# A change to a kernel

A Trainium2 kernel in Tile for eight cores. Each change is traced through the code before it is run; then its result is given, and at the end why.

## The inputs

From the reference program:

~~~python
D_MODEL = 1024
BATCH = 1
SEQ = 1024
DEPTH = 1
N_MEM = 256
D_MIX = D_MODEL
CHUNK = 128
GM_GROUPS = 4
GM_WIDTH = D_MIX // 2
GM_DIM = GM_WIDTH // GM_GROUPS
SB_WIDTH = D_MIX - GM_WIDTH
SB_HEADS = 8
SB_HEAD_DIM = SB_WIDTH // SB_HEADS
Q_BLOCK = 128
IN_COLS = 2 * GM_WIDTH + 3 * SB_WIDTH
X_HEADS = 4
X_HEAD_DIM = D_MODEL // X_HEADS
D_FF = 4 * D_MODEL
EPS = 1e-6
kernel_name = "hybrid_gmlp_stickbreaking_memxattn_block"
_drawn_inputs = setup_float32
def setup_float32(seed: int = 0) -> dict:
    key = jax.random.key(0)
    ks = jax.random.split(key, 20)
    f32 = jnp.float32
    def nrm(k, shape, scale):
        return jax.random.normal(k, shape, f32) * scale
    def gain(k, shape):
        return 1.0 + 0.02 * jax.random.normal(k, shape, f32)
    L = DEPTH
    return {
        "x": jax.random.normal(ks[0], (BATCH, SEQ, D_MODEL), f32),
        "mem": jax.random.normal(ks[1], (BATCH, N_MEM, D_MODEL), f32),
        "norm_mix_g": gain(ks[2], (L, D_MODEL)),
        "w_in": nrm(ks[3], (L, D_MODEL, IN_COLS), D_MODEL ** -0.5),
        "gm_v_norm_g": gain(ks[4], (L, GM_WIDTH)),
        "w_spatial": nrm(ks[5], (L, GM_GROUPS, CHUNK, CHUNK), 0.5 * CHUNK ** -0.5),
        "b_spatial": 1.0 + 0.01 * jax.random.normal(ks[6], (L, GM_GROUPS, CHUNK), f32),
        "head_norm_g": gain(ks[7], (L, D_MIX)),
        "w_out": nrm(ks[8], (L, D_MIX, D_MODEL), D_MIX ** -0.5),
        "norm_cross_g": gain(ks[9], (L, D_MODEL)),
        "norm_mem_g": gain(ks[10], (L, D_MODEL)),
        "w_cq": nrm(ks[11], (L, D_MODEL, D_MODEL), D_MODEL ** -0.5),
        "w_ckv": nrm(ks[12], (L, D_MODEL, 2 * D_MODEL), D_MODEL ** -0.5),
        "w_co": nrm(ks[13], (L, D_MODEL, D_MODEL), D_MODEL ** -0.5),
        "norm_ffn_g": gain(ks[14], (L, D_MODEL)),
        "w_ff1": nrm(ks[15], (L, D_MODEL, D_FF), D_MODEL ** -0.5),
        "w_ff2": nrm(ks[16], (L, D_FF, D_MODEL), D_FF ** -0.5),
        "norm_final_g": gain(ks[17], (D_MODEL,)),
    }
def setup_float32(seed=0):
    import zlib
    import numpy as np
    out = dict(_drawn_inputs(seed))
    spreads = {}
    factors = {'norm_mix_g': 3.179,
     'gm_v_norm_g': 8.0,
     'b_spatial': 8.0,
     'head_norm_g': 3.79,
     'norm_cross_g': 8.0,
     'norm_mem_g': 8.0,
     'norm_ffn_g': 3.796,
     'norm_final_g': 2.864}
    for name, (base, spread) in spreads.items():
        noise = np.random.default_rng([zlib.crc32(name.encode()), seed]).standard_normal(out[name].shape)
        drawn = base * np.exp(spread * noise) if base else spread * noise
        out[name] = __import__('jax').numpy.asarray(drawn.astype(out[name].dtype))
    for name, factor in factors.items():
        out[name] = (out[name] * factor).astype(out[name].dtype)
    return out
def setup_inputs():
    return {k: jnp.asarray(v).astype(jnp.bfloat16) for k, v in setup_float32(0).items()}
~~~

## The kernel

This version passes the check below.

~~~python
import concourse.bass as bass
from concourse import mybir
from concourse.libnrt import (
    PhysicalAddress,
    get_dma_mask_from_physical,
    logical_to_physical_core_id,
)
BF = mybir.dt.bfloat16
F32 = mybir.dt.float32
FH = mybir.dt.float16
ACT = mybir.ActivationFunctionType
ALU = mybir.AluOpType
AX = mybir.AxisListType
POOL = mybir.EngineType.Pool
EPS = 1e-6
NEG = -1.0e30
GELU_C = 0.044715
ORDER = (4, 1, 2, 3, 5, 6, 7)
GELU_S = 0.7978845608028654 * GELU_C
def input_shard_spec():
    return {
        "x": (None, ("core_a", "core_b", "hbm"), None),
        "mem": (None, "hbm", None),
        "w_cq": (None, None, ("core_a", "core_b")),
        "w_co": (None, ("core_a", "core_b"), None),
        "w_ff1": (None, None, "hbm"),
        "w_ff2": (None, "hbm", None),
    }
def _peer(arm, rank_of):
    me = arm.logical % 8
    to = rank_of(me)
    phys = logical_to_physical_core_id(
        arm.logical - me + to, arm.node_id_4 & 1, trn_type="TRN2"
    )
    pa = PhysicalAddress.from_phys(phys)
    return me, pa, get_dma_mask_from_physical(int(arm) % 128, phys)
def _lanes(arm, r):
    me = arm.logical % 8
    own = int(arm) % 128
    frm = logical_to_physical_core_id(
        arm.logical - me + r, arm.node_id_4 & 1, trn_type="TRN2"
    )
    return bin(get_dma_mask_from_physical(frm, own)).count("1")
def kernel(tc, ins, outs):
    nc = tc.nc
    P = 128
    out = outs[0]
    groups = [list(range(8))]
    pe, dve, act, pool, sp = nc.tensor, nc.vector, nc.scalar, nc.gpsimd, nc.sync
    pid_sp = sp.partition_id()
    ENG = {mybir.EngineType.PE, mybir.EngineType.Activation, mybir.EngineType.DVE, POOL}
    with (
        tc.sbuf_pool(name="keep", bufs=1) as kp,
        tc.sbuf_pool(name="rot", bufs=2) as rp,
        tc.sbuf_pool(name="big", bufs=4) as bp,
        tc.psum_pool(name="ps", bufs=4) as pp,
        tc.psum_pool(name="ps2", bufs=2) as pt,
        tc.psum_pool(name="ps1", bufs=2) as pa1,
        tc.manual_schedule(engines=ENG),
    ):
        def mmps(shape=(P, 512), name="mm"):
            return pp.tile(list(shape), F32, name=name, tag="mm")
        def tpps(name="tp", dt=BF):
            return pt.tile([P, 8, P], dt, name=name, tag="tp")
        def b2(name, dt=FH, shape=(P, 1024)):
            return rp.tile(list(shape), dt, name=name, tag="b2", bufs=7)
        def f2(name):
            return rp.tile([P, 512], F32, name=name, tag="f2", bufs=5)
        def junk(name):
            return rp.tile([P, 1024], BF, name=name, tag="junk", bufs=1)
        xall = bp.tile([P, 2, 8, 512], BF, name="xall", tag="big")
        w_gm = bp.tile([P, 8, 1024], BF, name="w_gm", tag="big")
        w_o = bp.tile([P, 8, 1024], BF, name="w_o", tag="big")
        rb_all = rp.tile([64, 8, P], F32, name="rb_all", tag="f4", bufs=2)
        r_all = kp.tile([P, 8, 1], F32, name="r_all")
        a2a_dst = kp.tile([P, 8, 64], FH, name="a2a_dst")
        m_all = rp.tile([P, 8, 8, P], FH, name="m_all", tag="mn", bufs=2)
        n_all = rp.tile([P, 8, 1024], FH, name="n_all", tag="mn", bufs=2)
        hp_t = kp.tile([P, 8, P], BF, name="hp_t")
        yp_t = kp.tile([P, 1024], BF, name="yp_t")
        xo = kp.tile([P, 1024], BF, name="xo")
        sp.dma_start(xo[:], ins["x"][0])
        mem_sb = b2("mem_sb", BF)
        act.dma_start(mem_sb[:], ins["mem"][0])
        vec_a = kp.tile([16, P], BF, name="vec_a")
        vec_b = kp.tile([32, P], BF, name="vec_b")
        for j, nm in enumerate(["norm_mix_g", "norm_mem_g"]):
            act.dma_start(vec_a[8 * j : 8 * j + 8, :], ins[nm][0].rearrange("(k p) -> k p", p=P))
        w_in = ins["w_in"][0].rearrange("(k p) c -> p k c", p=P)
        w_qkv = rp.tile([P, 8, 3, 64], BF, name="w_qkv", tag="f4", bufs=2)
        w_sb = w_in[:, :, 1024:2560].rearrange("p k (t c) -> p k t c", t=3)
        for t in range(3):
            sp.dma_start(w_qkv[:, :, t, :], w_sb[:, :, t, bass.ds(pid_sp * 64, 64)])
        pool.memset(vec_b[:], 0.0)
        for j, nm in enumerate(["head_norm_g", "norm_cross_g", "norm_ffn_g"]):
            sp.dma_start(vec_b[8 * j : 8 * j + 8, :], ins[nm][0].rearrange("(k p) -> k p", p=P))
        sp.dma_start(vec_b[24:28, :], ins["b_spatial"][0])
        def const(name, fill, op, val, dt=BF, sg=1):
            t = kp.tile([P, P], dt, name=name)
            pool.memset(t[:], val)
            pool.affine_select(
                out=t[:], in_=t[:], compare_op=op, fill=fill, base=0,
                pattern=[[-sg, P]], channel_multiplier=sg,
            )
            return t
        eps = kp.tile([P, 1], F32, name="eps")
        pool.memset(eps[:], EPS)
        warm = kp.tile([P, 1], F32, name="warm")
        act.activation(warm[:], eps[:], ACT.Sqrt)
        mhalf = kp.tile([P, 8], F32, name="mhalf")
        pool.memset(mhalf[:], -0.5)
        ident = const("ident", 1.0, ALU.not_equal, 0.0)
        ident16 = const("ident16", 1.0, ALU.not_equal, 0.0, FH)
        one64 = kp.tile([P, 64], F32, name="one64")
        pool.memset(one64[:], 1.0)
        cmask = const("cmask", 0.0, ALU.is_ge, NEG)
        negtri = const("negtri", 0.0, ALU.is_ge, -1.0)
        def rstd(dst, ss, n, on="pool", bias=EPS):
            t = rp.tile([P, dst.shape[-1]], F32, name="rstd_t", tag="rstd_t")
            if on == "act":
                act.activation(t[:], ss, ACT.Sqrt, scale=1.0 / n, bias=eps[:])
                dve.reciprocal(dst, t[:])
            else:
                dve.tensor_scalar(t[:], ss, 1.0 / n, bias, ALU.mult, ALU.add)
                pool.tensor_tensor(dst, t[:], mhalf[:, 0 : dst.shape[-1]], ALU.pow)
        zt = kp.tile([P, 512], FH, name="zt")
        pool.memset(zt[:], 0.0)
        def spin(n, tag="tp"):
            t = (pt if tag == "tp" else pa1).tile([P, 512], F32, name="spin", tag=tag)
            for _ in range(n):
                pe.matmul(t[:], ident16[:], zt[:], start=True, stop=True)
        def small(name, w=1):
            return kp.tile([P, w], F32, name=name)
        def gate(dst, src):
            pool.tensor_copy(dst, src)
        with tc.collective(
            replica_groups=groups,
            shared_outs=[xall[:], rb_all[:], r_all[:], a2a_dst[:], m_all[:], n_all[:], hp_t[:], yp_t[:]],
            sems=8,
        ) as cc:
            s_x0, s_x1, s_r, s_a2a, s_m, s_n, s_h, s_y = cc.sems
            ss, so_, ro = small("ss", 2), small("so_"), small("ro")
            xrT = kp.tile([P, 8, P], BF, name="xrT")
            xr_ps = tpps("xr_ps")
            for k in range(8):
                pe.transpose(xr_ps[:, k, :], xo[:, k * P : (k + 1) * P], ident[:])
            for hf in range(2):
                c = slice(hf * 512, hf * 512 + 512)
                ks = slice(4 * hf, 4 * hf + 4)
                act.copy(xrT[:, ks], xr_ps[:, ks])
                jb = rp.tile([P, 512], BF, name="junkb", tag="a", bufs=3)
                dve.scalar_tensor_tensor(
                    jb[:], xo[:, c], 1.0, xo[:, c], ALU.mult, ALU.mult, accum_out=ss[:, hf : hf + 1]
                )
                inc = cc.remote_dma_broadcast_einops(
                    xall[:, hf], xrT[:, ks].rearrange("p k t -> p (k t)"),
                    remote_sem=(s_x0, s_x1)[hf], repeat="R p f -> S p R f",
                )
                cc.wait_inc((s_x0, s_x1)[hf], inc, acquire=[xall[:, hf]])
            xv = xall[:].rearrange("p h r (k t) -> p h r k t", k=4)
            dve.tensor_tensor(so_[:], ss[:, 0:1], ss[:, 1:2], ALU.add)
            rstd(ro[:], so_[:], 1024, "act")
            gv_ps = tpps("gv_ps")
            pe.transpose(gv_ps[:, 0, 0:16], vec_a[:], ident[0:16, 0:16])
            gvec = kp.tile([P, 48], F32, name="gvec")
            act.copy(gvec[:, 0:16], gv_ps[:, 0, 0:16])
            g_mix, g_mem, g_head, g_cross, g_ffn = (gvec[:, 8 * j : 8 * j + 8] for j in range(5))
            b_sp = gvec[:, 40:44]
            spin(4, "av")
            sm, rm = small("sm"), small("rm")
            jm = junk("junkm")
            act.activation(jm[:], mem_sb[:], ACT.Square, accum_out=sm[:])
            dgr = kp.tile([P, P], F32, name="dgr")
            dve.tensor_scalar(dgr[:], ident[:], ro[:], None, ALU.mult)
            rb_ps = mmps(name="rb_ps")
            pe.matmul(rb_ps[0:64, 0:P], one64[:], dgr[:], start=True, stop=True)
            rb = kp.tile([64, P], F32, name="rb")
            act.copy(rb[:], rb_ps[0:64, 0:P])
            spin(1, "av")
            inc = cc.remote_dma_broadcast_einops(r_all[:], ro[:], remote_sem=s_r, repeat="R p f -> S p R f")
            inc += cc.remote_dma_broadcast_einops(rb_all[:], rb[:], remote_sem=s_r, repeat="R p f -> S p R f")
            cc.wait_inc(s_r, inc, acquire=[r_all[:], rb_all[:]])
            def gb(g, k0, n, w=P):
                return g[:, k0 : k0 + n].unsqueeze(2).to_broadcast([P, n, w])
            wg = kp.tile([P, 8, 192], FH, name="wg")
            wf = w_qkv[:].rearrange("p k t c -> p k (t c)")
            def wg_f(hf):
                ks = slice(4 * hf, 4 * hf + 4)
                dve.tensor_tensor(wg[:, ks], wf[:, ks], gb(g_mix, 4 * hf, 4, 192), ALU.mult)
            w_qk, w_v = wg[:, :, 0:128], wg[:, :, 128:192]
            xon = b2("xon")
            for hf in range(2):
                c = slice(hf * 512, hf * 512 + 512)
                dve.tensor_scalar(xon[:, c], xo[:, c], ro[:], None, ALU.mult)
            wg_f(0)
            xoT = kp.tile([P, 8, P], FH, name="xoT")
            def own_t():
                xo_ps = tpps("xo_ps", FH)
                for k in range(8):
                    pe.transpose(xo_ps[:, k, :], xon[:, k * P : (k + 1) * P], ident16[:])
                for k in range(8):
                    act.activation(xoT[:, k], xo_ps[:, k], ACT.Copy, scale=g_mix[:, k : k + 1])
            w_kv = rp.tile([P, 8, 512], BF, name="w_kv", tag="t8", bufs=1)
            ckv = ins["w_ckv"][0].rearrange("(k p) c -> p k c", p=P)
            hoff = (pid_sp // 2) * 256
            w_cq = kp.tile([P, 8, 256], BF, name="w_cq")
            w_co = kp.tile([P, 2, 1024], BF, name="w_co")
            wsp = kp.tile([P, 4, P], BF, name="wsp")
            gmg = kp.tile([P, 512], BF, name="gmg")
            gfin = kp.tile([P, 1024], BF, name="gfin")
            for d in (w_kv[0:1, 0, 0:1], w_kv[0:1, 0, 256:257], w_cq[0:1, 0, 0:1], w_gm[0:1, 0, 512:513],
                      w_gm[0:1, 0, 0:1], w_co[0:1, 0, 0:1], wsp[0:1, 0, 0:1], gmg[0:1, 0:1]):
                gate(d, rb[0:1, 0:1])
            sp.dma_start(w_kv[:, :, 0:256], ckv[:, :, bass.ds(hoff, 256)])
            sp.dma_start(w_cq[:], ins["w_cq"][0].rearrange("(k p) c -> p k c", p=P))
            sp.dma_start(w_gm[:, :, 512:1024], w_in[:, :, 512:1024])
            sp.dma_start(w_gm[:, :, 0:512], w_in[:, :, 0:512])
            sp.dma_start(wsp[:], ins["w_spatial"][0].rearrange("g t s -> t g s"))
            sp.dma_start(gmg[:], ins["gm_v_norm_g"][0].partition_broadcast(P))
            sp.dma_start(w_kv[:, :, 256:512], ckv[:, :, bass.ds(hoff + 1024, 256)])
            sp.dma_start(w_co[:], ins["w_co"][0].rearrange("(k p) c -> p k c", p=P))
            wo_r = ins["w_out"][0].rearrange("(k p) c -> p k c", p=P)
            for h in range(2):
                gate(w_o[0:1, 4 * h, 0:1], rb[0:1, 0:1])
                sp.dma_start(w_o[:, 4 * h : 4 * h + 4, :], wo_r[:, 4 * h : 4 * h + 4, :])
            rstd(rm[:], sm[:], 1024, "act")
            act.activation(warm[:], rm[:], ACT.Softplus)
            memn = b2("memn")
            dve.tensor_scalar(memn[:], mem_sb[:], rm[:], None, ALU.mult)
            wg_f(1)
            memT = b2("memT", FH, (P, 8, P))
            def mem_t():
                mt_ps = tpps("mt_ps", FH)
                for k in range(8):
                    pe.transpose(mt_ps[:, k, :], memn[:, k * P : (k + 1) * P], ident16[:])
                dve.tensor_tensor(memT[:], mt_ps[:], gb(g_mem, 0, 8), ALU.mult)
            def gv2_t():
                gv_ps = tpps("gv2_ps")
                pe.transpose(gv_ps[:, 1, 0:32], vec_b[:], ident[0:32, 0:32])
                act.copy(gvec[:, 16:48], gv_ps[:, 1, 0:32])
                act.activation(g_cross, g_cross, ACT.Copy, scale=1.0 / 16.0)
            own_t()
            spin(1, "av")
            mem_t()
            spin(1, "av")
            so, eps_s = small("so"), small("eps_s")
            so_b = kp.tile([P, 1], BF, name="so_b")
            dve.tensor_scalar(so_b[:], ro[:], 1.0, None, ALU.min)
            dve.tensor_copy(so[:], so_b[:])
            xs = b2("xs")
            dve.tensor_scalar(xs[:], xo[:], so[:], None, ALU.mult)
            dve.scalar_tensor_tensor(eps_s[:], so[:], EPS, so[:], ALU.mult, ALU.mult)
            dg = kp.tile([P, P], BF, name="dg")
            dve.tensor_scalar(dg[:], ident[:], so[:], None, ALU.mult)
            ones = kp.tile([P, 1], BF, name="ones")
            pool.memset(ones[:], 1.0)
            xsT = b2("xsT", FH, (P, 8, P))
            def xs_t():
                xs_ps = tpps("xs_ps", FH)
                for k in range(8):
                    pe.transpose(xs_ps[:, k, :], xs[:, k * P : (k + 1) * P], ident16[:])
                box["xs"] = xs_ps
            qT = kp.tile([P, 1024], FH, name="qT")
            kT = kp.tile([P, 1024], FH, name="kT")
            pool.memset(kT[64:128, :], -1.0)
            pool.memset(qT[64:128, :], 0.0)
            v_sb = kp.tile([P, 8, 64], FH, name="v_sb")
            qps = [mmps(name="qps0"), mmps(name="qps1")]
            vps = mmps(name="vps")
            def v_mm(hf, b0):
                for b in range(b0, b0 + 4):
                    for k in range(4 * hf, 4 * hf + 4):
                        pe.matmul(
                            vps[:, b * 64 : b * 64 + 64], xv[:, hf, b, k - 4 * hf, :], w_v[:, k, :],
                            start=k == 0 and b == 0, stop=k == 7, skip_group_check=True,
                        )
                if hf and b0:
                    dve.tensor_tensor(
                        v_sb[:], vps[:].rearrange("p (b d) -> p b d", b=8), r_all[:].to_broadcast([P, 8, 64]), ALU.mult
                    )
            for hf in range(2):
                for n in (1, 0):
                    for k4 in range(4):
                        k = 4 * hf + k4
                        pe.matmul(
                            qps[n][:].rearrange("p (r t) -> p r t", r=4), w_qk[:, k, :],
                            xv[:, hf, 4 * n : 4 * n + 4, k4, :], start=k == 0, stop=k == 7,
                        )
                    if hf:
                        sl = slice(n * 512, n * 512 + 512)
                        rbn = rb_all[:, 4 * n : 4 * n + 4, :].rearrange("p r t -> p (r t)")
                        dve.scalar_tensor_tensor(qT[0:64, sl], qps[n][0:64, :], 0.125, rbn, ALU.mult, ALU.mult)
                        dve.tensor_tensor(kT[0:64, sl], qps[n][64:128, :], rbn, ALU.mult)
                if hf == 0:
                    v_mm(0, 0)
                    v_mm(0, 4)
                    gv2_t()
            kvT = kp.tile([P, 4, P], FH, name="kvT")
            wqT = kp.tile([P, 2, 8, P], BF, name="wqT")
            m_src = b2("m_src", FH, (P, 8, P))
            wsT = kp.tile([P, 4, P], BF, name="wsT")
            box = {}
            def f_kv(j, q):
                if q == 0 and j % 2 == 0:
                    box["kv"] = mmps(name="kv_ps")
                kv_ps = box["kv"]
                for k in range(4 * q, 4 * q + 4):
                    pe.matmul(
                        kv_ps[:, j * P : (j + 1) * P], w_kv[:, k, j * P : (j + 1) * P], memT[:, k, :],
                        start=k == 0, stop=k == 7,
                    )
                if q and j % 2:
                    (act.copy if j == 3 else dve.tensor_copy)(
                        kvT[:, j - 1 : j + 1].rearrange("p a b -> p (a b)"), kv_ps[:, (j - 1) * P : (j + 1) * P]
                    )
            def f_wq(db, q):
                if q == 0:
                    box["wq"] = tpps("wq_ps")
                wq_ps = box["wq"]
                for k in range(4 * q, 4 * q + 4):
                    pe.transpose(wq_ps[:, k, :], w_cq[:, k, db * P : (db + 1) * P], ident[:])
                if q:
                    (act.copy if db else dve.tensor_copy)(wqT[:, db], wq_ps[:])
            def f_m(q):
                mps = mmps(name="mps")
                for k4 in range(4):
                    k = 4 * q + k4
                    for db in range(2):
                        pe.matmul(
                            mps[:, k4 * P : (k4 + 1) * P], wqT[:, db, k, :], kvT[:, db, :], start=db == 0, stop=db == 1
                        )
                box["m", q] = mps
            def m_ev(q):
                mps = box["m", q]
                dve.tensor_tensor(
                    m_src[:, 4 * q : 4 * q + 4, :], mps[:].rearrange("p (k m) -> p k m", k=4),
                    gb(g_cross, 4 * q, 4), ALU.mult,
                )
                if q:
                    inc = cc.remote_dma_broadcast_einops(
                        m_all[:].rearrange("p r k m -> p r (k m)"), m_src[:].rearrange("p k m -> p (k m)"),
                        remote_sem=s_m, repeat="R p f -> S p R f",
                    )
                    cc.wait_inc(s_m, inc, acquire=[m_all[:]])
            def f_wsm():
                pool.affine_select(
                    out=wsp[:], in_=wsp[:], compare_op=ALU.is_ge, fill=0.0, base=0,
                    pattern=[[0, 4], [-1, P]], channel_multiplier=1,
                )
            def f_ws():
                wsT_ps = tpps("wsT_ps")
                for g in range(4):
                    pe.transpose(wsT_ps[:, g, :], wsp[:, g, :], ident[:])
                box["ws"] = wsT_ps
            def f_wsc():
                act.copy(wsT[:], box["ws"][:, 0:4, :])
            v_mm(1, 0)
            v_mm(1, 4)
            fill = [lambda j=j, q=q: f_kv(j, q) for j in (0, 1) for q in (0, 1)]
            fill += [lambda db=db, q=q: f_wq(db, q) for db in (0, 1) for q in (0, 1)]
            work = []
            for th in (1, 0):
                for i in reversed(range(4 * th + 4)):
                    t0 = max(128 * i, 512 * th)
                    work.append((th, i, t0, 512 * th + 512 - t0))
            spb, tb = {}, {}
            a2a_src = kp.tile([P, 8, 64], FH, name="a2a_src")
            def zmm(ps, i, t0, w, stop, aug=None):
                diag = t0 == 128 * i
                pe.matmul(
                    ps[:, 0:w], kT[:, i * P : (i + 1) * P],
                    qT[:, t0 : t0 + w] if aug is None else aug[:],
                    start=True, stop=stop and not diag, skip_group_check=True,
                )
                if diag:
                    pe.matmul(ps[:, 0:P], ident[:], cmask[:], start=False, stop=stop, skip_group_check=True)
            for n, (th, i, t0, w) in enumerate(work):
                z = mmps(name="z")
                zmm(z, i, t0, w, True)
                s_t = kp.tile([P, w], FH, name=f"sp{th}{i}")
                spb[th, i] = s_t
                act.activation(s_t[:], z[:, 0:w], ACT.Softplus)
                if i > 0:
                    wn = 512 * th + 512 - max(128 * (i - 1), 512 * th)
                    c_t = kp.tile([P, wn], FH, name=f"c{th}{i - 1}")
                    tb[th, i - 1] = c_t
                    lo = wn - w
                    if lo:
                        pool.memset(c_t[64:128, 0:lo], 0.0)
                    pool.tensor_copy(c_t[64:128, lo:wn], s_t[0:64, :])
                    dve.tensor_copy(c_t[0:64, :], qT[0:64, 512 * th + 512 - wn : 512 * th + 512])
                    dve.tensor_tensor(c_t[64:128, lo:wn], c_t[64:128, lo:wn], s_t[64:128, :], ALU.add)
                    if (th, i) in tb:
                        dve.tensor_tensor(c_t[64:128, lo:wn], c_t[64:128, lo:wn], tb[th, i][64:128, :], ALU.add)
                if n >= 2 and fill:
                    fill.pop(0)()
            while fill:
                fill.pop(0)()
            act.activation(warm[:], spb[0, 0][:, 0:1], ACT.Exp)
            gel = []
            def g_mm(j):
                ps = mmps(name="gps")
                for k in range(8):
                    pe.matmul(ps[:], xoT[:, k, :], w_gm[:, k, j * 512 : j * 512 + 512], start=k == 0, stop=k == 7)
                box["g", j] = ps
            def g_ev(j):
                ps, hs, w = box["g", j], f2("hs"), f2("w")
                act.activation(hs[:], ps[:], ACT.Copy, scale=0.5)
                act.activation(w[:], ps[:], ACT.Square)
                gel.append((hs, w))
            def g_w(j):
                hs, w = gel[j]
                dve.scalar_tensor_tensor(w[:], w[:], 1.0 / GELU_C, hs[:], ALU.add, ALU.mult)
            def g_act(j):
                hs, w = gel[j]
                act.activation(w[:], w[:], ACT.Tanh, scale=2.0 * GELU_S)
            def g_hs(j):
                hs, w = gel[j]
                dve.scalar_tensor_tensor(hs[:], w[:], 1.0, hs[:], ALU.add, ALU.mult)
            vn = kp.tile([P, 4, P], FH, name="vn")
            mga = kp.tile([P, 4, P], FH, name="mga")
            def rs_start(name, ss, n):
                w = ss.shape[-1]
                t, r = small(name + "t", w), small(name + "r", w)
                dve.tensor_scalar(t[:], ss, 1.0 / n, EPS, ALU.mult, ALU.add)
                pool.tensor_tensor(r[:], t[:], mhalf[:, 0:w], ALU.pow)
                return r
            def sumsq(name, src, w, n):
                o = small(name, n)
                jq = rp.tile([P, n * w], BF, name=name + "j", tag="jq", bufs=1)
                for g in range(n):
                    c = slice(g * w, g * w + w)
                    dve.scalar_tensor_tensor(
                        jq[:, c], src[:, c], 1.0, src[:, c], ALU.mult, ALU.mult, accum_out=o[:, g : g + 1]
                    )
                return o
            def g_norm():
                box["r4"] = rs_start("r4", sumsq("s4", gel[0][0], P, 4)[:], 128)
            def g_vn():
                g4 = gel[0][0][:].rearrange("p (g d) -> p g d", g=4)
                for g in range(4):
                    dve.scalar_tensor_tensor(
                        vn[:, g, :], g4[:, g, :], box["r4"][:, g : g + 1], gmg[:, g * P : (g + 1) * P], ALU.mult, ALU.mult
                    )
            def g_mix_mm():
                u_sb = gel[1][0]
                mx = mmps(name="mx")
                for g in range(4):
                    pe.matmul(mx[:, g * P : (g + 1) * P], wsT[:, g, :], vn[:, g, :], start=True, stop=True)
                ga = f2("ga")
                for g in range(4):
                    dve.scalar_tensor_tensor(
                        ga[:, g * P : (g + 1) * P], mx[:, g * P : (g + 1) * P], b_sp[:, g : g + 1],
                        u_sb[:, g * P : (g + 1) * P], ALU.add, ALU.mult,
                    )
                box["ga"] = ga
            def g_s4a():
                ga = box["ga"]
                box["r4a"] = rs_start("r4a", sumsq("s4a", ga, P, 4)[:], 128)
            def g_out():
                dve.tensor_tensor(
                    mga[:], box["ga"][:].rearrange("p (g d) -> p g d", g=4),
                    box["r4a"][:].unsqueeze(2).to_broadcast([P, 4, P]), ALU.mult,
                )
            def av_norm(th):
                sq = rp.tile([P, 4, 64], F32, name="sq", tag="f2", bufs=5)
                if th:
                    act.activation(sq[:], avs[th][:], ACT.Square)
                else:
                    av_sb = rp.tile([P, 4, 64], F32, name="av_sb", tag="f2", bufs=5)
                    dve.tensor_copy(av_sb[:], avs[th][:])
                    g_out()
                    o_tp(0)
                    dve.tensor_tensor(sq[:], av_sb[:], av_sb[:], ALU.mult)
                    avs[th] = av_sb
                s8 = small(f"s8{th}", 4)
                dve.tensor_reduce(s8[:], sq[:], AX.X, ALU.add)
                if th:
                    box["r8", th] = rs_start(f"r8{th}", s8[:], 64)
                else:
                    r, t = small("r80", 4), small("r80t", 4)
                    mt0(0)
                    act.activation(t[:], s8[:], ACT.Sqrt, scale=1.0 / 64, bias=eps[:])
                    for j in range(1, 4):
                        mt0(j)
                    av_out(1)
                    dve.reciprocal(r[:], t[:])
                    box["r8", th] = r
            def av_out(th):
                dve.tensor_tensor(
                    a2a_src[:, 4 * th : 4 * th + 4], avs[th][:],
                    box["r8", th][:].unsqueeze(2).to_broadcast([P, 4, 64]), ALU.mult,
                )
            mT = kp.tile([P, 4, P], FH, name="mT")
            mTd = kp.tile([P, 2, P], FH, name="mTd")
            mTa = kp.tile([P, 2, P], FH, name="mTa")
            ops = []
            def o_tp(hf):
                m_ps = pt.tile([P, 4, P], F32, name="m_ps", tag="tp")
                box["mt"] = m_ps
                for j in range(4):
                    src = mga[:, j, :] if hf == 0 else a2a_dst[:, 2 * j : 2 * j + 2, :].rearrange("p a d -> p (a d)")
                    pe.matmul(m_ps[:, j, :], src, dg[:], start=j == 0, stop=True, skip_group_check=True)
                if hf:
                    dve.tensor_tensor(mTd[:], m_ps[:, 0:2, :], gb(g_head, 4, 2), ALU.mult)
                    for j in (0, 1):
                        act.activation(mTa[:, j, :], m_ps[:, 2 + j, :], ACT.Copy, scale=g_head[:, 6 + j : 7 + j])
            def mt0(j):
                act.activation(mT[:, j, :], box["mt"][:, j, :], ACT.Copy, scale=g_head[:, j : j + 1])
            def o_mm(hf, n, k0=0, k1=4):
                for k in range(4 * hf + k0, 4 * hf + k1):
                    for c in range(4):
                        pe.matmul(
                            ops[n][:, c * P : (c + 1) * P], w_o[:, k, (4 * n + c) * P : (4 * n + c + 1) * P],
                            (mT, mTd, mTa)[max(k // 2 - 1, 0)][:, k % (2 if hf else 4), :], start=k == 0 and c == 0, stop=k == 7, skip_group_check=True,
                        )
            avs = [pa1.tile([P, 4, 64], F32, name=f"av{t}", tag="av") for t in range(2)]
            order = work[:8] + work[:7:-1]
            def L(n):
                th, i, t0, w = order[n]
                ps = mmps(name="L")
                zmm(ps, i, t0, w, False, tb.get((th, i)))
                pe.matmul(ps[:, 0:w], negtri[:], spb[th, i][:], start=False, stop=True, skip_group_check=True)
                a = rp.tile([P, 512], FH, name="a", tag="a", bufs=3)
                act.activation(a[:, 0:w], ps[:, 0:w], ACT.Exp)
                box["a", n] = a
            def A(n):
                th, i, t0, w = order[n]
                a = box["a", n]
                for j in range(w // P):
                    tbk = t0 // P + j - 4 * th
                    pe.matmul(
                        avs[th][:, tbk, :], a[:, j * P : (j + 1) * P], v_sb[:, i, :],
                        start=n in (0, 8) and j == 0, stop=i == (0 if th else tbk), skip_group_check=True,
                    )
            f_wsm()
            g_mm(1)
            g_mm(0)
            g_ev(1)
            L(0)
            g_w(0)
            g_act(0)
            L(1)
            f_m(0)
            g_ev(0)
            m_ev(0)
            g_hs(0)
            L(2)
            A(0)
            g_norm()
            g_w(1)
            L(3)
            A(1)
            f_m(1)
            f_ws()
            f_wsc()
            m_ev(1)
            L(4)
            g_act(1)
            A(2)
            L(5)
            A(3)
            g_vn()
            g_hs(1)
            L(6)
            A(4)
            L(7)
            A(5)
            g_mix_mm()
            g_s4a()
            f_kv(2, 0)
            L(8)
            A(6)
            f_kv(2, 1)
            A(7)
            av_norm(1)
            L(9)
            f_kv(3, 0)
            L(10)
            A(8)
            L(11)
            f_kv(3, 1)
            A(9)
            A(10)
            act.activation(warm[:], box["a", 11][:, 0:1], ACT.Sqrt)
            A(11)
            xs_t()
            av_norm(0)
            av_out(0)
            inc = cc.remote_dma_broadcast_einops(
                a2a_dst[:], a2a_src[:], remote_sem=s_a2a, rearrange="R p S f -> S p R f"
            )
            cc.wait_inc(s_a2a, inc, acquire=[a2a_dst[:]])
            n_src = b2("n_src")
            for n in range(2):
                nps = mmps(name="nps")
                for db in range(2):
                    pe.matmul(
                        nps[:], kvT[:, 2 + db, :], w_co[:, db, n * 512 : n * 512 + 512], start=db == 0, stop=db == 1
                    )
                dve.tensor_copy(n_src[:, n * 512 : n * 512 + 512], nps[:])
            act.activation(warm[:], eps[:], ACT.Exp)
            inc = cc.remote_dma_broadcast_einops(
                n_all[:], n_src[:], remote_sem=s_n, repeat="R p f -> S p R f"
            )
            cc.wait_inc(s_n, inc, acquire=[n_all[:]])
            w1r = ins["w_ff1"][0].rearrange("(k p) f -> p k f", p=P)
            w2r = ins["w_ff2"][0].rearrange("(f p) d -> p f d", p=P)
            w1 = [bp.tile([P, 8, 1024], BF, name=f"w1_{h}", tag="big") for h in range(2)]
            w2 = [bp.tile([P, 8, 1024], BF, name=f"w2_{h}", tag="big") for h in range(2)]
            for h in range(2):
                for q in range(2):
                    gate(w1[h][0:1, 0, q * 512 : q * 512 + 1], n_src[0:1, 1023:1024])
                    sp.dma_start(
                        w1[h][:, :, q * 512 : q * 512 + 512],
                        w1r[:, :, h * 1024 + q * 512 : h * 1024 + q * 512 + 512],
                    )
            ops += [mmps(name="ops0"), mmps(name="ops1")]
            o_mm(0, 0)
            o_mm(0, 1, 0, 2)
            o_tp(1)
            dve.tensor_copy(xsT[:], box["xs"][:])
            o_mm(0, 1, 2, 4)
            t1, r1 = small("t1"), small("r1")
            h1T = b2("h1T", FH, (P, 8, P))
            def ssq(name, src):
                sq_t = rp.tile([P, 8, P], BF, name=name, tag="junk", bufs=1)
                ps = pa1.tile([P, 1], F32, name=name + "_ps", tag="av")
                def part(n):
                    for k in range(4 * n, 4 * n + 4):
                        pe.matmul(ps[:], sq_t[:, k, :], ones[:], start=k == 0, stop=k == 7)
                act.activation(sq_t[:, 0:4], src[:, 0:4], ACT.Square)
                act.activation(sq_t[:, 4:6], src[:, 4:6], ACT.Square)
                dve.tensor_tensor(sq_t[:, 6:8], src[:, 6:8], src[:, 6:8], ALU.mult)
                return ps, part
            for n in range(2):
                o_mm(1, n)
                dve.tensor_tensor(
                    h1T[:, 4 * n : 4 * n + 4], ops[n][:].rearrange("p (k t) -> p k t", k=4),
                    xsT[:, 4 * n : 4 * n + 4], ALU.add,
                )
            s1_ps, s1_mm = ssq("sq1", h1T)
            mx4, nb4, sum4, rc4 = (small(n, 4) for n in ("mx4", "nb4", "sum4", "rc4"))
            pr, pn, pT = b2("pr", FH, (P, 4, 256)), b2("pn", FH, (P, 4, 256)), b2("pT", FH, (P, 8, P))
            scs = {}
            def sc_mm(h, hf, k0=0, k1=4):
                if hf == 0:
                    scs[h] = mmps(name="sc")
                for k in range(4 * hf + k0, 4 * hf + k1):
                    pe.matmul(
                        scs[h][:, 0:256].rearrange("p (r m) -> p r m", r=2), h1T[:, k, :],
                        m_all[:, 2 * h : 2 * h + 2, k, :], start=k == 0, stop=k == 7,
                    )
            def sm_exp(h):
                s = slice(h, h + 1)
                dve.tensor_scalar(nb4[:, s], mx4[:, s], r1[:], -1.0, ALU.mult, ALU.mult)
                act.activation(
                    pr[:, h, :], scs[h][:, 0:256], ACT.Exp, bias=nb4[:, s], scale=r1[:], accum_out=sum4[:, s]
                )
            def sm_div(h):
                s = slice(h, h + 1)
                dve.reciprocal(rc4[:, s], sum4[:, s])
                dve.tensor_scalar(pn[:, h, :], pr[:, h, :], rc4[:, s], so[:], ALU.mult, ALU.mult)
            def sm_tp(h):
                p_ps = tpps("p_ps", FH)
                for m in range(2):
                    pe.transpose(p_ps[:, m, :], pn[:, h, m * P : (m + 1) * P], ident16[:])
                box["p", h] = p_ps
            def sm_cp(h):
                act.copy(pT[:, 2 * h : 2 * h + 2], box["p", h][:, 0:2])
            def c_mm(h, ns=(0, 1)):
                for n in ns:
                    for c in range(4):
                        for k in (2 * h, 2 * h + 1):
                            pe.matmul(
                                cps[n][:, c * P : (c + 1) * P], n_all[:, k, (4 * n + c) * P : (4 * n + c + 1) * P],
                                pT[:, k, :], start=k == 0 and c == 0, stop=k == 7, skip_group_check=True,
                            )
            sc_mm(0, 0)
            sc_mm(1, 0)
            sc_mm(0, 1, 0, 2)
            s1_mm(0)
            s1_mm(1)
            dve.tensor_scalar(t1[:], s1_ps[:], 1.0 / 1024, eps_s[:], ALU.mult, ALU.add)
            pool.tensor_tensor(r1[:], t1[:], mhalf[:, 0:1], ALU.pow)
            sc_mm(0, 1, 2, 4)
            sc_mm(1, 1)
            sc_mm(2, 0)
            sc_mm(2, 1)
            def sm_mx(h):
                dve.tensor_reduce(mx4[:, h : h + 1], scs[h][:, 0:256], AX.X, ALU.max)
            sm_mx(0)
            sm_exp(0)
            sm_mx(1)
            sm_exp(1)
            sm_div(0)
            sc_mm(3, 0)
            sm_tp(0)
            sm_cp(0)
            sm_mx(2)
            sm_exp(2)
            sc_mm(3, 1)
            sm_div(1)
            cps = [mmps(name="cps0"), mmps(name="cps1")]
            c_mm(0, (0,))
            sm_tp(1)
            sm_cp(1)
            sm_mx(3)
            sm_exp(3)
            sm_div(2)
            sm_div(3)
            c_mm(0, (1,))
            c_mm(1, (0,))
            sm_tp(2)
            sm_cp(2)
            c_mm(1, (1,))
            sm_tp(3)
            sm_cp(3)
            c_mm(2, (0,))
            c_mm(3, (0,))
            c_mm(2, (1,))
            c_mm(3, (1,))
            h2T = b2("h2T", FH, (P, 8, P))
            h2 = tpps("h2", FH)
            hm_t = b2("hm_t", BF, (P, 8, P))
            hT = rp.tile([P, 2, 16, P], BF, name="hT", tag="t8", bufs=1)
            groups_ = ((0, 0), (0, 1), (0, 2), (0, 3), (1, 0), (1, 1), (1, 2), (1, 3))
            fpss = {}
            def f1(who, g, hf):
                if hf == 0:
                    fpss[who, g] = mmps(name="fps")
                fps, src = fpss[who, g], (hm_t, hp_t)[who]
                for k in range(4 * hf, 4 * hf + 4):
                    for f4 in range(4):
                        f = 4 * g + f4
                        pe.matmul(
                            fps[:, f4 * P : f4 * P + P], w1[f // 8][:, k, (f % 8) * P : (f % 8) * P + P],
                            src[:, k, :], start=k == 0 and f4 == 0, stop=k == 7, skip_group_check=True,
                        )
                if hf:
                    rl = f2("rl")
                    act.activation(rl[:], fps[:], ACT.Relu)
                    dve.tensor_tensor(
                        hT[:, who, 4 * g : 4 * g + 4].rearrange("p b t -> p (b t)"), fps[:], rl[:], ALU.mult
                    )
            for n in range(2):
                ks = slice(4 * n, 4 * n + 4)
                dve.tensor_tensor(h2T[:, ks], cps[n][:].rearrange("p (k t) -> p k t", k=4), h1T[:, ks], ALU.add)
                if n:
                    dve.tensor_tensor(hm_t[:, ks], h2T[:, ks], gb(g_ffn, 4, 4), ALU.mult)
                else:
                    for k in range(4):
                        act.activation(hm_t[:, k], h2T[:, k], ACT.Copy, scale=g_ffn[:, k : k + 1])
                    for k in range(4):
                        pe.transpose(h2[:, k, :], h2T[:, k, :], ident16[:])
                    f1(0, 0, 0)
            for arm in tc.SwitchCoreId([POOL], n=256):
                me, pa, mask = _peer(arm, lambda r: r ^ 1)
                cc.remote_dma(
                    hp_t[:], hm_t[:], remote_sem=s_h, pid=pa.pnc, routing_id=pa.rid, dma_engine_mask=mask
                )
            cc.wait_inc(s_h, 16, acquire=[hp_t[:]])
            for h in range(2):
                for q in range(2):
                    gate(w2[h][0:1, q * 4, 0:1], hm_t[0:1, 7, 0:1])
                    sp.dma_start(
                        w2[h][:, q * 4 : q * 4 + 4, :], w2r[:, h * 8 + q * 4 : h * 8 + q * 4 + 4, :]
                    )
            gate(gfin[0:1, 0:1], hm_t[0:1, 7, 0:1])
            sp.dma_start(gfin[:], ins["norm_final_g"][:].partition_broadcast(P))
            s2_ps, s2_mm = ssq("sq2", h2T)
            t2, r2, r2q = small("t2"), small("r2"), small("r2q")
            f1(0, 1, 0)
            f1(0, 0, 1)
            f1(0, 1, 1)
            s2_mm(0)
            s2_mm(1)
            act.activation(t2[:], s2_ps[:], ACT.Sqrt, scale=1.0 / 1024, bias=eps_s[:])
            dve.reciprocal(r2[:], t2[:])
            dve.tensor_tensor(r2q[:], r2[:], r2[:], ALU.mult)
            dve.tensor_tensor(r2q[:], r2q[:], so[:], ALU.mult)
            for k in range(4, 8):
                pe.transpose(h2[:, k, :], h2T[:, k, :], ident16[:])
            h2 = h2[:].rearrange("p k d -> p (k d)")
            for who, g in groups_[2:]:
                f1(who, g, 0)
                f1(who, g, 1)
            ys = b2("ys", BF)
            for n in range(2):
                yps = mmps(name="yps")
                for f in range(16):
                    pe.matmul(
                        yps[:], hT[:, 1, f, :], w2[f // 8][:, f % 8, n * 512 : n * 512 + 512], start=f == 0, stop=f == 15
                    )
                act.copy(ys[:, n * 512 : n * 512 + 512], yps[:])
            for arm in tc.SwitchCoreId([POOL], n=256):
                me, pa, mask = _peer(arm, lambda r: r ^ 1)
                cc.remote_dma(
                    yp_t[:], ys[:], remote_sem=s_y, pid=pa.pnc, routing_id=pa.rid, dma_engine_mask=mask
                )
            cc.wait_inc(s_y, 16, acquire=[yp_t[:]])
        fin = rp.tile([P, 8, 1024], BF, name="fin", tag="mn", bufs=2)
        q = rp.tile([P, 1024], F32, name="q", tag="f4", bufs=2)
        dve.scalar_tensor_tensor(q[:], yp_t[:], r2q[:], h2, ALU.mult, ALU.add)
        y = rp.tile([P, 1024], F32, name="y", tag="f4", bufs=2)
        sf = kp.tile([P, 3], F32, name="sf")
        qb = rp.tile([P, 1024], BF, name="qb", tag="b2", bufs=7)
        pb = kp.tile([P, 1], F32, name="pb")
        rf = kp.tile([P, 1], F32, name="rf")
        junk = rp.tile([P, 1024], BF, name="junk3", tag="junk", bufs=1)
        pieces = ((0, 512), (512, 416), (928, 96))
        for n, (c0, w) in enumerate(pieces):
            sl = slice(c0, c0 + w)
            yps = mmps(name="yps2")
            for f in range(16):
                pe.matmul(yps[:, 0:w], hT[:, 0, f, :], w2[f // 8][:, f % 8, sl], start=f == 0, stop=f == 15)
            dve.scalar_tensor_tensor(y[:, sl], yps[:, 0:w], r2q[:], q[:, sl], ALU.mult, ALU.add)
            act.activation(junk[:, sl], y[:, sl], ACT.Square, accum_out=sf[:, n : n + 1])
            if n == 0:
                dve.tensor_tensor(qb[:, sl], y[:, sl], gfin[:, sl], ALU.mult)
                dve.scalar_tensor_tensor(pb[:], sf[:, 0:1], 1.0 / 1024, eps_s[:], ALU.mult, ALU.add)
            if n == 2:
                dve.scalar_tensor_tensor(pb[:], sf[:, 1:2], 1.0 / 1024, pb[:], ALU.mult, ALU.add)
                for c0, w in pieces[1:]:
                    sl = slice(c0, c0 + w)
                    (pool if c0 == 512 else dve).tensor_tensor(qb[:, sl], y[:, sl], gfin[:, sl], ALU.mult)
        act.activation(rf[:], sf[:, 2:3], ACT.Sqrt, scale=1.0 / 1024, bias=pb[:])
        dve.reciprocal(rf[:], rf[:])
        ob = rp.tile([P, 1024], BF, name="ob", tag="b2", bufs=7)
        act.activation(ob[:, 0:256], qb[:, 0:256], ACT.Copy, scale=rf[:])
        dve.tensor_scalar(ob[:, 256:1024], qb[:, 256:1024], rf[:], None, ALU.mult)
        with tc.collective(replica_groups=groups, shared_outs=[fin[:]], sems=7) as cc:
            for arm in tc.SwitchCoreId([POOL], n=256):
                me, pa, mask = _peer(arm, lambda r: 0)
                if me:
                    cc.remote_dma(
                        fin[:, me, :], ob[:], remote_sem=cc.sems[me - 1], pid=pa.pnc, routing_id=pa.rid,
                        dma_engine_mask=mask,
                    )
                else:
                    cc.wait_entry_barrier(synchronizes=[])
                    for r in range(1, 8):
                        cc.wait_inc(cc.sems[r - 1], _lanes(arm, r), acquire=[fin[:, r, :]])
        outr = out[0].rearrange("(r p) d -> p r d", p=P)
        with tc.If(pid_sp == 0):
            sp.dma_start(outr[:, 0, :], ob[:])
            for r in ORDER:
                sp.dma_start(outr[:, r, :], fin[:, r, :])
~~~

## The check

Each version is built for the chip and then run in the instruction-level simulator with its race detector on. The run must end, and the outputs must be finite and agree with the reference within bounds. A version can fail by a data race, a semaphore race, a deadlock, NaN or inf, wrong values, a read of memory that it has not written, or a refusal by the build. The simulator fills memory that was never written with NaN and refuses most reads of bytes that still belong to an earlier tile. Tile gives a tile its slot at its first write; tiles of one tag take their slots in the order in which the code first writes them, while other ready work may be reordered; a deadlock over slots is found when the kernel is built.

## Change 1, to the kernel above

~~~diff
--- before.py
+++ after.py
@@ -801,48 +801,106 @@
             cc.wait_inc(s_y, 16, acquire=[yp_t[:]])
         fin = rp.tile([P, 8, 1024], BF, name="fin", tag="mn", bufs=2)
         q = rp.tile([P, 1024], F32, name="q", tag="f4", bufs=2)
+        y = rp.tile([P, 1024], F32, name="y", tag="f4", bufs=2)
+        yT = b2("yT", BF, (P, 8, P))
+        qb = b2("qb", BF)
+        ob = b2("ob", BF)
+        junk = rp.tile([P, 1024], BF, name="junk3", tag="junk", bufs=1)
+        stat = [(kp.tile([P, 4], F32, name=f"sf{c}"), kp.tile([P, 1], F32, name=f"pb{c}"), kp.tile([P, 1], F32, name=f"rf{c}")) for c in range(2)]
         dve.scalar_tensor_tensor(q[:], yp_t[:], r2q[:], h2, ALU.mult, ALU.add)
-        y = rp.tile([P, 1024], F32, name="y", tag="f4", bufs=2)
-        sf = kp.tile([P, 3], F32, name="sf")
-        qb = rp.tile([P, 1024], BF, name="qb", tag="b2", bufs=7)
-        pb = kp.tile([P, 1], F32, name="pb")
-        rf = kp.tile([P, 1], F32, name="rf")
-        junk = rp.tile([P, 1024], BF, name="junk3", tag="junk", bufs=1)
-        pieces = ((0, 512), (512, 416), (928, 96))
-        for n, (c0, w) in enumerate(pieces):
-            sl = slice(c0, c0 + w)
-            yps = mmps(name="yps2")
-            for f in range(16):
-                pe.matmul(yps[:, 0:w], hT[:, 0, f, :], w2[f // 8][:, f % 8, sl], start=f == 0, stop=f == 15)
-            dve.scalar_tensor_tensor(y[:, sl], yps[:, 0:w], r2q[:], q[:, sl], ALU.mult, ALU.add)
-            act.activation(junk[:, sl], y[:, sl], ACT.Square, accum_out=sf[:, n : n + 1])
-            if n == 0:
-                dve.tensor_tensor(qb[:, sl], y[:, sl], gfin[:, sl], ALU.mult)
-                dve.scalar_tensor_tensor(pb[:], sf[:, 0:1], 1.0 / 1024, eps_s[:], ALU.mult, ALU.add)
-            if n == 2:
-                dve.scalar_tensor_tensor(pb[:], sf[:, 1:2], 1.0 / 1024, pb[:], ALU.mult, ALU.add)
-                for c0, w in pieces[1:]:
-                    sl = slice(c0, c0 + w)
-                    (pool if c0 == 512 else dve).tensor_tensor(qb[:, sl], y[:, sl], gfin[:, sl], ALU.mult)
-        act.activation(rf[:], sf[:, 2:3], ACT.Sqrt, scale=1.0 / 1024, bias=pb[:])
-        dve.reciprocal(rf[:], rf[:])
-        ob = rp.tile([P, 1024], BF, name="ob", tag="b2", bufs=7)
-        act.activation(ob[:, 0:256], qb[:, 0:256], ACT.Copy, scale=rf[:])
-        dve.tensor_scalar(ob[:, 256:1024], qb[:, 256:1024], rf[:], None, ALU.mult)
-        with tc.collective(replica_groups=groups, shared_outs=[fin[:]], sems=7) as cc:
-            for arm in tc.SwitchCoreId([POOL], n=256):
-                me, pa, mask = _peer(arm, lambda r: 0)
-                if me:
-                    cc.remote_dma(
-                        fin[:, me, :], ob[:], remote_sem=cc.sems[me - 1], pid=pa.pnc, routing_id=pa.rid,
-                        dma_engine_mask=mask,
-                    )
-                else:
-                    cc.wait_entry_barrier(synchronizes=[])
-                    for r in range(1, 8):
-                        cc.wait_inc(cc.sems[r - 1], _lanes(arm, r), acquire=[fin[:, r, :]])
+        def down(c, k0, k1, copy):
+            t = slice(64 * c, 64 * c + 64)
+            ps = mmps((P, k1 - k0, 64), name="yps2")
+            yield
+            for k in range(k0, k1):
+                for f in range(16):
+                    pe.matmul(
+                        ps[:, k - k0, :], w2[f // 8][:, f % 8, k * P : k * P + P], hT[:, 0, f, t],
+                        start=f == 0, stop=f == 15,
+                    )
+                if k < k1 - 1:
+                    yield
+            copy(yT[:, k0:k1, t], ps[:])
+            yield
+        def back(c, tp, k0, k1):
+            n = 64 + 64 * c
+            for k in range(k0, k1):
+                pe.transpose(tp[0:n, k, :], yT[:, k, 0:n], ident16[:])
+        def rows(c, tp, k0, k1, n, last):
+            t, sl = slice(64 * c, 64 * c + 64), slice(k0 * P, k1 * P)
+            sf, pb, rf = stat[c]
+            dve.scalar_tensor_tensor(
+                y[t, sl], tp[t, k0:k1, :].rearrange("p k d -> p (k d)"), r2q[t], q[t, sl], ALU.mult, ALU.add
+            )
+            act.activation(junk[t, sl], y[t, sl], ACT.Square, accum_out=sf[t, n : n + 1])
+            if last:
+                act.activation(rf[t], sf[t, n : n + 1], ACT.Sqrt, scale=1.0 / 1024, bias=pb[t])
+            dve.tensor_tensor(qb[t, sl], y[t, sl], gfin[t, sl], ALU.mult)
+            if not last:
+                dve.scalar_tensor_tensor(
+                    pb[t], sf[t, n : n + 1], 1.0 / 1024, (pb if n else eps_s)[t], ALU.mult, ALU.add
+                )
+        def scale(c):
+            t = slice(64 * c, 64 * c + 64)
+            rf = stat[c][2]
+            dve.reciprocal(rf[t], rf[t])
+            act.activation(ob[t, 0:256], qb[t, 0:256], ACT.Copy, scale=rf[t])
+            dve.tensor_scalar(ob[t, 256:1024], qb[t, 256:1024], rf[t], None, ALU.mult)
+        def run(g):
+            for _ in g:
+                pass
         outr = out[0].rearrange("(r p) d -> p r d", p=P)
-        with tc.If(pid_sp == 0):
-            sp.dma_start(outr[:, 0, :], ob[:])
-            for r in ORDER:
-                sp.dma_start(outr[:, r, :], fin[:, r, :])
+        with tc.collective(replica_groups=groups, shared_outs=[fin[:]], sems=14) as cc:
+            def deliver(c):
+                t = slice(64 * c, 64 * c + 64)
+                sems = cc.sems[7 * c : 7 * c + 7]
+                for arm in tc.SwitchCoreId([POOL], n=256):
+                    me, pa, mask = _peer(arm, lambda r: 0)
+                    if me:
+                        cc.remote_dma(
+                            fin[t, me, :], ob[t, :], remote_sem=sems[me - 1], pid=pa.pnc, routing_id=pa.rid,
+                            dma_engine_mask=mask,
+                        )
+                    else:
+                        if c == 0:
+                            cc.wait_entry_barrier(synchronizes=[])
+                        for r in range(1, 8):
+                            cc.wait_inc(sems[r - 1], _lanes(arm, r), acquire=[fin[t, r, :]])
+                with tc.If(pid_sp == 0):
+                    sp.dma_start(outr[t, 0, :], ob[t, :])
+                    for r in (ORDER if c == 0 else ORDER[0:1]):
+                        sp.dma_start(outr[t, r, :], fin[t, r, :])
+                    if c:
+                        for r in ORDER[1:]:
+                            sp.dma_start(outr[t, r, :], fin[t, r, :])
+            tpa, tpb = None, None
+            run(down(0, 0, 4, act.copy))
+            run(down(0, 4, 8, act.copy))
+            tpa = tpps("tpa")
+            back(0, tpa, 0, 4)
+            rows(0, tpa, 0, 4, 0, False)
+            b0 = down(1, 0, 4, act.copy)
+            next(b0)
+            next(b0)
+            back(0, tpa, 4, 8)
+            rows(0, tpa, 4, 8, 1, True)
+            scale(0)
+            run(b0)
+            deliver(0)
+            tpb = tpps("tpb")
+            b1 = down(1, 4, 6, act.copy)
+            next(b1)
+            next(b1)
+            back(1, tpb, 0, 4)
+            rows(1, tpb, 0, 4, 0, False)
+            run(b1)
+            run(down(1, 6, 7, act.copy))
+            back(1, tpb, 4, 6)
+            rows(1, tpb, 4, 6, 1, False)
+            run(down(1, 7, 8, act.copy))
+            back(1, tpb, 6, 7)
+            rows(1, tpb, 6, 7, 2, False)
+            back(1, tpb, 7, 8)
+            rows(1, tpb, 7, 8, 3, True)
+            scale(1)
+            deliver(1)
~~~

### Trace

1. Inventory, in diff order.
 - Tiles: `y` is declared beside `q` (tag "f4", 2 slots). `yT` is a new "b2" tile, BF, 2 KiB per partition. `qb`, `ob` stay in "b2"; `junk3` stays in "junk". `stat` holds two sets of `sf` (4 columns), `pb`, `rf` in `kp`, where one set stood before.
 - `down`: "mm" PSUM tiles of shape (P, k1-k0, 64), with `w2` stationary and `hT` moving; result copied to `yT`.
 - `back`: PE transposes of `yT` into a "tp" tile, with `ident16`.
 - `rows`, `scale`: the old epilogue, on 64-partition halves.
 - Collective: 14 semaphores instead of 7, opened before the down projection; `deliver` called twice, with the `tc.If` store inside it.
 - Driver: interleaves generators for half 0 and half 1.

2. Names. Does a closure pick up a wrong object? `q` served as a loop variable earlier, but `q = rp.tile(...)` is the last assignment before `rows` runs. `h2` is already the rearranged view. `junk` is rebound after its last call as a function. `box`, `run`, `scale` and `back` clash with nothing. Each name resolves to the intended tile.

3. `down` by hand. For c=0, k=0, f=0..15, lhsT is `w2[f // 8][:, f % 8, 0:128]` (128 hidden by 128 features) and rhs is `hT[:, 0, f, 0:64]`. The output is [128 features, 64 tokens], which fits `ps[:, 0, :]`. For k=3 it is `ps[:, 3, :]`; a 4-block tile takes 4*64*4 = 1024 bytes, inside one bank. Every feature block sums all 16 f, as the removed loop did.

4. Accumulation bits: does `start=f == 0` at k=1 harm k=0? The Trainium skill's PSUM page says that `first_mm` clears bits over the whole bank and leaves data alone. The k=0 group has had its sixteenth matmul by then, so nothing accumulates onto it later. In the interleaved runs, `back` writes "tp" banks, not the open tile's bank. The sums survive.

5. Generator trips. `b0 = down(1,0,4)`: the first `next` only calls `mmps`, the second runs k=0. `run(b0)` runs k=1,2,3, then the copy. `b1 = down(1,4,6)`: alloc, k=4, then under `run` k=5 and the copy. `down(1,6,7)` and `down(1,7,8)`: after the first yield, the single block and the copy, since `k < k1 - 1` is false. The copies cover yT blocks 0-3, 4-5, 6, 7 for tokens 64-127, and 0-3, 4-7 for tokens 0-63. Nothing is left unwritten.

6. `back` reads. c=0 has n=64: `yT[:, k, 0:64]`, written by the first two runs. c=1 has n=128: tokens 0-127 of block k. `back(1, tpb, 0, 4)` comes after `run(b0)`; `back(1, tpb, 4, 6)` after `run(b1)`; blocks 6 and 7 after their own runs. The output `tp[0:n, k, :]` is [n, 128], which is in.T. `rows(1)` reads partitions 64-127, tokens 64-127, so the transpose lands them where `q` and `gfin` expect them.

7. Operand types of `back`. `yT` is BF, `tpps("tpa")` defaults to BF, and the identity is `ident16`, FH. Does the mix break anything? The PSUM page has a transpose write the input dtype uncast, and output and input agree here. The identity's 1.0 is exact in fp16, so values are kept if each operand is read at its own type. The kernel mixes BF and FH in plain matmuls (`negtri` with `spb`, `mga` with `dg`), but all its other transposes match the identity to the data. Whether the builder demands that match is not printed and the Trainium skill does not say. This stays open as a risk of refusal.

8. 2-byte transpose writes: the PSUM page warns about pairs. The innermost run is 128 elements from an offset of k*256 bytes, even and 4-byte aligned, so each element lands at its own address.

9. "tp" slots. The order is p_ps (four), `h2`, `tpa`, `tpb`, over 2 slots. `tpa` takes the slot of the last p_ps, freed by `sm_cp(3)`. `tpb` needs `h2` or `tpa` gone. `h2` is last read by the `q` instruction, which leads this part on DVE and waits only for `yp_t`. `tpa` is finished by `rows(0, tpa, 4, 8, ...)`. Neither waits on a `tpb` write, so no cycle.

10. Same-bank use: PE writes `tpa` blocks 4-7 while DVE may read blocks 0-3. Tile serializes two engines on one bank within a tensor, so the writes wait for the read. The order is DVE read, then PE, which is acyclic.

11. "b2" slots, 7. First writes: ..., `h1T`, `pr`, `pn`, `pT`, `h2T`, `hm_t`, `ys`, `yT`, `qb`, `ob`. Among the seven before `yT`, `h1T` ends at the h2T add, and `pr`, `pn`, `pT` end with the softmax and `c_mm`. Those four free slots suffice for three tiles. In "f4", `q` is still written before `y`; `rb_all` and `w_qkv` are long dead. `stat` adds only a few small columns.

12. Engine order. ACT: copy, copy, Square (rows 0), Square, Sqrt, then `scale(0)`'s copy, then `b0`'s copy. Sqrt needs `pb`, written on DVE in the earlier `rows` call. PE's `back(1, tpb, 0, 4)` waits on `b0`'s copy, which waits on `scale(0)`, which waits on `tpa`, already issued on PE. The chain runs forward.

13. Statistics. c=0: pb = sf0/1024 + eps_s, rf = sqrt(sf1/1024 + pb). c=1: n=0 starts from `eps_s`, n=1 and n=2 add to `pb`, n=3 closes in `rf`. Widths 512+256+128+128 = 1024. Each `sf` column is written on `t` before it is read on `t`. `y = tp*r2q + q` has one PSUM input, and its SBUF operands all start at partition 64c.

14. Precision: `yT` rounds the local partial sum to BF; the peer's partial, `ys`, already travels in BF. The added error is of the same size, and statistics stay F32.

15. Delivery. Core r in half c sends `ob[t]` to `fin[t, r]` on `sems[r-1]`, index 7c + r - 1: 0-6, then 7-13, all distinct. Core 0 waits `_lanes(arm, r)` on each. Could 64 partitions change the count? The DMA page says all 16 SWDGE engines post whatever the shape; how the masked remote form counts is not printed, but the same mask gives both sides.

16. `ob` race: half 1 writes `ob[64:128]` while half 0's DMAs read `ob[0:64]`; partitions are disjoint. The same holds for `fin`. The SP stores of half 0 read `fin[0:64, r]` after the acquires; ORDER plus row 0 covers all eight rows in both branches. The mid-program `tc.If` branches on an SP value and holds only SP DMAs.

17. Entry barrier: core 0 waits on it only in `c == 0`, ahead of both halves. The collective opens after `m_all` and `n_all` are last read, so `fin`'s slot frees without any later work. Pool has no compute after `deliver(0)`, so its block there stalls no engine. How the second `remote_dma` in a sender's arm relates to the barrier is not printed; the first one on the same queue precedes it.

18. Weighing. No certain fault was met. The riskiest new access is the transpose of BF `yT` against FH `ident16`: values are closed by the matching BF output of `tpps("tpa")`, while a builder refusal is possible. Next come the semaphore counts of the half-height sends and the conditional store inside the collective. The forecast is a pass, with refusal by the build as the main alternative.

Verdict before the run: it passes the check (chance of passing: 66 in 100).

### Result

The version was refused by the build.

~~~text
AssertionError: matmul(is_transpose=True)/transpose: in_ (lhsT) has dtype dt.bfloat16 and identity (rhs) dt.float16; the identity must have in_'s dtype (the compiler back end fails NEFF generation with NCC_IBIR035 "Transpose matmult requires matching input types"); build the identity tile in in_'s dtype
~~~

## Trying a fix

Step 7 already found this fault and left it open as a risk of refusal. In `back`, `in_` is `yT`, dt.bfloat16, while the identity is `ident16`, dt.float16; the message demands an identity of in_'s dtype. The kernel already holds `ident` in BF, so naming that tile suffices.

~~~diff
--- before.py
+++ after.py
@@ -826,5 +826,5 @@
             n = 64 + 64 * c
             for k in range(k0, k1):
-                pe.transpose(tp[0:n, k, :], yT[:, k, 0:n], ident16[:])
+                pe.transpose(tp[0:n, k, :], yT[:, k, 0:n], ident[:])
         def rows(c, tp, k0, k1, n, last):
             t, sl = slice(64 * c, 64 * c + 64), slice(k0 * P, k1 * P)
~~~

With `ident`, data, identity and the `tpps` output are all BF, as in the kernel's `xr_ps` transposes, and `ident` is never rewritten. No tile or count is added. The refusal may have hidden a second fault: the half-height sends counted by `_lanes`, the store inside the collective, or half 1's transposes of all 128 tokens. The weight stays on a pass, with real doubt over the delivery. Chance of passing: 66 in 100.

The patched version passed the check.

The pass confirms `ident` in `back`, and with it, for this check, the sends counted by `_lanes`, the stores inside the collective and half 1's transposes of 128 tokens, none of which was tested alone; the patched version was not run on a chip. The patch cures the fault for the check: the operand types now match. It adds no order and gives up no part of the change, and the printed code shows no other transpose to mend.

## Why change 1 failed

The deciding rule comes from the message: a PE transpose needs an identity of its input's dtype. Plain matmuls in this kernel may mix the two types, but a transpose may not.

The removed lines had no transpose: they computed `yps` with tokens on the partitions already. The change turned the down projection to feature-major, so `back` had to transpose, and all sixteen transposes that it would emit took the wrong identity.

On a chip. The build refuses this version, so no program exists and nothing reaches a chip.

The trace in hindsight. Step 7 met the exact operands, noted that "all its other transposes match the identity to the data", and then left it as "This stays open as a risk of refusal". It weighed the mix against ordinary matmuls such as `negtri` with `spb`, whose tolerance says nothing about a transpose. Step 18 ranked the mismatch first among the risks, yet forecast a pass. The printed code keeps two identities, `ident` and `ident16`, side by side and chooses between them by data dtype in every existing transpose, so the new pairing should have outweighed the open verdict.

Step 10 is right for `tpa` but leaves out `tpb`, where DVE reads and PE writes alternate several times under the same tensor-level serialization. Step 15 says that core 0 "waits" on each semaphore; `cc.wait_inc` only declares the count and holds no engine, and later accesses to the acquired `fin` rows wait. If the Pool "block" in step 17 means these lines, there is none; its conclusion that no engine is stalled by them holds.

The run showed no second fault: the patched version passed the check.

To carry over. When a change adds a PE transpose, compare the declared dtype of the data tile with that of the identity tile; the build refuses an identity whose dtype differs from the input's, here float16 against bfloat16, even where plain matmuls in the same kernel mix the two.
